# A change to a kernel

A Trainium2 kernel in raw Bass. Each change is traced through the code before it is run; then its result is given, and at the end why.

## The inputs

From the reference program:

~~~python
D_MODEL = 1024
BATCH = 1
SEQ = 1024
DEPTH = 2
GRID_W = 64
CTX_LEN = 256
EPS = 1e-6
NEG = -1e30
Q_BLOCK = 128
ROPE_DIM = 64
ROPE_THETA = 10000.0
A_HEADS = 8
A_KV_HEADS = 2
A_HEAD_DIM = ROPE_DIM
A_WINDOW = 128
B_HEADS = 4
B_HEAD_DIM = ROPE_DIM
C_HEADS = 4
C_Q_RANK = 256
C_KV_RANK = 128
C_NOPE_DIM = 128
C_ROPE_DIM = ROPE_DIM
C_V_DIM = 128
D_HEADS = 8
D_HEAD_DIM = 64
D_WIN_ROWS = 8
D_WIN_COLS = 16
MIX_EVEN = A_HEADS * A_HEAD_DIM + B_HEADS * 2 * B_HEAD_DIM
MIX_ODD = C_HEADS * C_V_DIM + D_HEADS * D_HEAD_DIM
EVEN_SPLITS = (A_HEADS * A_HEAD_DIM, A_KV_HEADS * A_HEAD_DIM, A_KV_HEADS * A_HEAD_DIM, B_HEADS * 2 * B_HEAD_DIM, B_HEADS * 2 * B_HEAD_DIM, B_HEADS * 2 * B_HEAD_DIM, MIX_EVEN)
ODD_SPLITS = (C_Q_RANK, C_KV_RANK, C_ROPE_DIM, D_HEADS * D_HEAD_DIM, D_HEADS * D_HEAD_DIM, D_HEADS * D_HEAD_DIM, MIX_ODD)
IN_EVEN = sum(EVEN_SPLITS)
IN_ODD = sum(ODD_SPLITS)
DEPTH_2 = 1
PLE_DIM = 256
HEAD_DIM = 64
ATTN_WIDTH = D_MODEL // 2
SSM_GROUP = 16
def setup_inputs(seed=0):
    out = dict(first_inputs(seed))
    for name, value in second_inputs(seed + 1).items():
        if name != "x":
            out[name + "_2"] = value
    return out
def setup_inputs(seed=0):
    import zlib
    import numpy as np
    out = dict(_drawn_inputs(seed))
    spreads = {}
    factors = {'ev_norm_g': 8.0,
     'ev_b_ada': 3.395,
     'ev_a_sink': 8.0,
     'ev_b_lambda': 8.0,
     'ev_b_subln_g': 8.0,
     'od_norm_g': 8.0,
     'od_b_ada': 4.978,
     'od_c_q_norm_g': 8.0,
     'od_c_kv_norm_g': 8.0,
     'od_d_rpb': 8.0,
     'final_norm_g': 3.056,
     'mix_norm_2': 8.0,
     'q_norm_2': 8.0,
     'k_norm_2': 8.0,
     'lambda_re_2': 64.0,
     'lambda_im_2': 55.016,
     'log_dt_2': 57.976,
     'b_re_2': 64.0,
     'b_im_2': 64.0,
     'c_re_2': 64.0,
     'c_im_2': 64.0,
     'b_glu_2': 40.836,
     'ple_norm_2': 64.0,
     'p_2': 2.893,
     'w_ple_gate_2': 4.329,
     'w_ple_proj_2': 2.895}
    for name, (base, spread) in spreads.items():
        noise = np.random.default_rng([zlib.crc32(name.encode()), seed]).standard_normal(out[name].shape)
        drawn = base * np.exp(spread * noise) if base else spread * noise
        out[name] = jnp.asarray(drawn.astype(out[name].dtype))
    for name, factor in factors.items():
        out[name] = (out[name] * factor).astype(out[name].dtype)
    return out
~~~

## The kernel

This version passes the check below. Parts that the changes do not touch are left out, as marked.

~~~python
import math
from contextlib import ExitStack
import numpy as np
import concourse.bass as bass
from concourse import mybir
F32 = mybir.dt.float32
ACT = mybir.ActivationFunctionType
ALU = mybir.AluOpType
AX_X = mybir.AxisListType.X
P = 128
D = 1024
KC = D // P
S = 1024
L = 256
NT = S // P
NTC = (S + L) // P
EPS = 1e-6
MASKED = -3e30
# ... lines 19 to 26 left out
def shape_constants():
# ... lines 28 to 37 left out
    window = np.where(np.abs(np.arange(384)[None] - P - p) <= 128, 0.0, MASKED)
    delta = p - (np.arange(1024)[None] - 7 * P)
    mult = dilated_multiplicity(delta)
# ... lines 41 to 48 left out
    grid = np.concatenate([add(np.tile(row_ok, (1, 3)) & col_ok), add(row_ok)], 1)
# ... lines 50 to 70 left out
    def bank(self, f):
        return self.tensor[:, self.banks[f % len(self.banks)], :]
    def wait_free(self, eng, f):
        if f >= len(self.banks):
            self.wait_drained(eng, f - len(self.banks))
    def wait_full(self, eng, f):
        eng.wait_ge(self.full, f + 1)
    def wait_drained(self, eng, f):
        eng.wait_ge(self.drained[self.side[f]], self.count[f])
# ... lines 80 to 83 left out
def build(nc, io, out):
    x, ctx_in = io["x"][0], io["ctx"][0]
    ctx = ExitStack()
    with ctx:
        def sb(name, n, dt=F32):
            return ctx.enter_context(nc.sbuf_tensor(name, [P, n], dt))
        def sem(name):
            return ctx.enter_context(nc.semaphore(name))
        dram = lambda name, shape: nc.dram_tensor(name, shape, F32, kind="Internal").ap()
# ... lines 93 to 101 stand in the diff
        y_ssm = dram("y_ssm", [S, 512])
        c_ordered = dram("c_ordered", [2, 2, 8, 16, 2, 64])
        end_weights = dram("end_weights", [P, 4096])
        out_weights = dram("out_weights", [2, P, 2304])
        rotations = dram("rotations", [P, 4096])
        toeplitz = dram("toeplitz", [16, 32, P])
        rpb_table = dram("rpb_table", [8, 8, 31, 24])
        hT = sb("hT", KC * (S + L))
        RQ = sb("RQ", 16384)
        RW = sb("RW", 2 * 4096)
        RP = sb("RP", 7168)
        RX = sb("RX", 3 * 1024)
# ... lines 114 to 116 left out
        cond = sb("cond", KC * 32)
# ... lines 118 to 120 left out
        gate = sb("gate", 2 * D)
        small = sb("small", 344)
        YR = sb("YR", 2 * 512)
        hT3 = hT[:, :].rearrange("p (k t) -> p k t", k=KC)
        def q_view(at, *shape):
            n = int(np.prod(shape))
            v = RQ[:, at:at + n]
            if len(shape) == 2:
                v = v.rearrange("p (a b) -> p a b", a=shape[0])
# ... lines 130 to 136 stand in the diff
        early = Ring(psum, [7], sem("first_modulation_full"), {"dve": sem("first_modulation_read")})
        s_first = sem("conditions_loaded")
# ... lines 139 to 174 left out
        s_scaled = sem("columns_scaled")
        s_rload = [sem(f"inverses{i}_loaded") for i in range(2)]
        s_inverse = {kind: sem(f"{kind}_sums_inverted") for kind in ACROSS}
        s_inverses = {kind: sem(f"{kind}_inverses_stored") for kind in ACROSS}
# ... lines 179 to 244 left out
        def new_weights(src, k, ncols, slot=None):
            if slot is None:
                slot = (len(slot_weights[0]) + len(slot_weights[1])) % 2
            before = slot_weights[slot][-1] if slot_weights[slot] else None
# ... lines 249 to 252 left out
        def kview(ap):
            return ap.rearrange("(k p) c -> p k c", p=P)
        def w_buf(n):
            w = weights[n]
            o, home = (w["slot"] % 2 * 4096, RW) if w["slot"] < 2 else ((w["slot"] - 2) * 4096, RQ)
            return home[:, o:o + w["k"] * w["c"]].rearrange("p (k c) -> p k c", k=w["k"])
# ... lines 259 to 285 left out
        def plan_groups(tiles, gain, modulated, by_columns=False):
# ... lines 287 to 289 left out
                g = {"tiles": tiles[at:at + n], "first": xn_count[0] + at, "after": None, "gain": gain, "mod": modulated,
                     "j": 1 if tiles[at] >= NT else 0, "by_columns": by_columns, "fills": [None] * KC, "planned": 0, "side": None}
# ... lines 292 to 309 left out
            r = {"kind": "norm", "tiles": [{"t": t, "x": new_x(), "rq": new_rms(), "xn": xn_count[0] + i}
                                           for i, t in enumerate(tiles)], "groups": gs, "jobs": jobs}
# ... lines 312 to 316 left out
        def plan_proj(src, k, ncols, kind, tiles, dst, side="dve", turns=0, lhs=None, gain=None, y=None, turned_by=None,
                      back=False, hooks=None, jobs={}, needs={}):
            n = new_weights(src, k, ncols)
            r = {"kind": kind, "w": n, "dst": dst, "turns": turns, "lhs": lhs or "h", "gain": gain, "y": y, "tiles": [],
                 "back": back}
# ... lines 322 to 335 left out
                r["tiles"].append(j)
# ... lines 337 to 376 left out
        def plan_seven(kind, src, tiles, dst, plain, pieces, sums_at, first_at, y=None, gain=None, back=False, turned_by=None):
            n = new_weights(src, KC, 512)
            turns = 0 if kind == "copy" else 4
            side = "dve" if kind == "rope" else "act"
            r = {"kind": kind, "w": n, "dst": dst, "turns": turns, "lhs": "h", "gain": gain, "y": y, "tiles": [], "back": back,
                 "plain": [], "seven": [], "slab": new_slab(n, pieces), "first_at": first_at}
            def tile(t):
                return {"t": t, "m": None, "hook": None, "jobs": [], "needs": None}
            def number_turn(j):
                if turns:
                    j["f"] = turn.new(turned_by or ("act" if j["t"] % 2 else "dve"))
                    j["st"] = new_stage(j["f"])
            if kind == "gate":
                first = len(y_free)
                y_free.extend([None] * len(tiles))
            for t in tiles[:plain]:
                j = tile(t)
                j["m"] = main.new(side)
                number_turn(j)
                r["plain"].append(j)
                r["tiles"].append(j)
            for t in tiles[plain::2]:
                a, b = tile(t), tile(t + 1)
                at = 2048 * (row_pairs[0] % 2)
                view = sums_at[:, at:at + 2048].rearrange("p (i k t) -> p i k t", i=4, k=4)
                q = new_quad(r["slab"], new_rows(hT3, t, t + 1, [view[:, i] for i in range(4)]))
                q["a"], q["b"] = a, b
                for j in (b, a) if kind == "qknorm" else ():
                    j["rq"] = new_rms()
                number_turn(b)
                number_turn(a)
                r["seven"].append(q)
                r["tiles"] += [a, b]
            if kind == "gate":
                y_free[first:] = [(s_stage, j["st"] + 1) for j in r["tiles"]]
            return r
        y_free = []
        gated_count, scaled_count = [0], [0]
        def plan_across(src, dst, columns, sums_at, first_at, y, inverse, context, back):
            n = new_weights(src, KC, 512)
            r = {"kind": "across", "w": n, "dst": dst, "context": [], "quads": [], "columns": [], "rows": [], "first_at": first_at,
                 "loads": [], "back": back}
            r["context"] = [main.new("act") for _ in range(4 if context else 0)]
            for g in range(2):
                r["columns"].append(new_columns(hT3[:, :, 512 * g:512 * g + 512], columns[g]))
            for b in range(2):
                block = [w_buf(n)[:, :, 256 * b + P * j:256 * b + P * j + P] for j in range(2)]
                at = 2048 * (row_pairs[0] % 2)
                view = sums_at[:, at:at + 2048].rearrange("p (i k t) -> p i k t", i=4, k=4)
                r["rows"].append(new_rows(None, *block, [view[:, j] for j in range(4)]))
                r["rows"][-1]["n"] = n
            def new_load(b, blocks, tok):
                gated_count[0] += 1
                y_free.append((s_gated, gated_count[0]))
                r["loads"].append({"g": len(y_free) - 1, "ready": gated_count[0], "y": y[:, b:b + blocks, tok], "blocks": blocks,
                                   "inverse": [inverse[2 * b + lane:2 * b + 2 * blocks:2, tok] for lane in range(2)]})
                return r["loads"][-1]
            r["context_loads"] = [new_load(b, 2, slice(S, S + L)) for b in (0, 2) if context]
            for g in range(2):
                for b in range(2):
                    q = new_quad(r["columns"][g], r["rows"][b])
                    q["halves"] = [(2 * b + j, g, new_load(2 * b + j, 1, slice(512 * g, 512 * g + 512))) for j in (1, 0)]
                    weights[n]["last"] = q["p3"]
                    r["quads"].append(q)
            r["gated"] = gated_count[0]
            return r
# ... lines 443 to 461 left out
        def plan_pairs(kind, pairs, scale, asides=()):
# ... lines 463 to 540 left out
            gs = plan_groups(tiles, gain, modulated, kind == "gated")
            for g in gs[1:] if kind == "gated" else ():
                g["side"] = "act"
            r = {"kind": kind, "w": ws, "yT": yT, "src": src, "dst": dst, "tiles": [], "groups": gs, "gated_here": False,
                 "jobs": planned([(place, gs[g], n) for place, g, n in schedule]), "pairs_out": [],
                 "slabs": [new_slab(n, p) for n, p in zip(ws, pieces)]}
            for i, t in enumerate(tiles):
                r["tiles"].append({"t": t, "m": [None, None], "x": new_x(), "xn": xn_count[0] + i, "rq": None, "rq2": None, "at": i,
                                   "turned": None})
            def turn_later(i):
                r["tiles"][i]["turned"] = [turn.new("dve"), turn.new("act")]
# ... lines 552 to 558 left out
                pair = {"at": p, "tiles": r["tiles"][2 * p:2 * p + 2], "quads": [None, None]}
                r["pairs_out"].append(pair)
                for name in ("rq", "rq2") if kind == "final" else ("rq",):
                    for j in pair["tiles"]:
# ... lines 563 to 568 left out
                        for i, j in enumerate(pair["tiles"]):
# ... lines 570 to 582 left out
        stages = []
        with_ctx, tokens = list(range(NTC)), list(range(NT))
# ... lines 585 to 600 left out
            r["tiles"] = [{"t": t, "m": main.new("dve"), "hook": None, "jobs": jobs.get(t, []), "now": now.get(t, []),
                           "needs": {4: gs[1], 8: gs[2]}.get(t)} for t in tiles]
            for j in r["tiles"]:
# ... lines 604 to 606 left out
                    r["tiles"][i]["f"] = turn.new("act")
                    r["tiles"][i]["st"] = new_stage(r["tiles"][i]["f"])
# ... lines 609 to 612 left out
        we = io["ev_w_in"][0]
        qaT, kaT, va = q_view(0, 4, 1280), q_view(5120, 2, 1280), q_view(7680, 10, 128)
        first_proj = plan_first(kview(we[:, 0:512]), with_ctx, qaT)
        stages += [first_proj,
                   plan_proj(kview(we[:, 512:768]), KC, 256, "kv_window", with_ctx, (kaT, va), turns=2)]
# ... lines 618 to 620 left out
        def short_first(k0, w):
            cuts = [0] + list(range(w % 512, w + 1, 512))
            return [{"at": a, "k0": k0 + a, "w": b - a, "add": None} for a, b in zip(cuts, cuts[1:]) if b > a]
        def banded_pieces(t, mask):
# ... lines 625 to 628 left out
            return local + [{"at": at, "k0": S, "w": L, "add": None}], tiles
        pairs = []
        for t in with_ctx:
            for hp in range(4):
                pieces, tiles = banded_pieces(t, lambda t, lo, hi: mask_window[:, (lo - t + 1) * P:(hi - t + 1) * P])
# ... lines 634 to 640 stand in the diff
        stages += [plan_seven(kind, kview(we[:, 768 + 512 * j:1280 + 512 * j]), with_ctx, dst_j, (2, 0, 0)[j], homes[j % 2],
                              RP[:, 0:4096], RQ[:, 15360:15616], turned_by="act")
                   for j, (kind, dst_j) in enumerate((("rope", qbT), ("rope", kbT), ("copy", vb)))]
        pairs = []
        for t in with_ctx:
            k0 = 0 if t < NT else S
            for h in range(4):
                pairs.append({"t": t, "hp": h, "first": h == 0, "last": h == 3, "pieces": short_first(k0, S + L - k0),
                              "key_tiles": list(range(k0 // P, NTC)),
                              "qk": [[(qbT[b:b + 64, h, t * P:(t + 1) * P], kbT[b:b + 64, h, :]) for b in (0, 64)]],
                              "v": vb, "vc": [128 * h], "y": 128 * h, "to": y_even[t * P:(t + 1) * P, 512:1024]})
# ... lines 652 to 663 stand in the diff
                v = hT3[:, :, S:S + L] if p == 1 else y[:, :, 256 * (p - 2):256 * (p - 1)]
                v = v.rearrange("p (k h) (q t) -> p h q k t", h=2, q=2)
                return [v[:, i // 2, i % 2] for i in range(4)]
# ... lines 667 to 669 left out
        stages.append(plan_out_pairs(io["ev_w_out"][0], with_ctx, yT, None, x_mid, "gated", 1, True,
                                     out_groups + [((4, 0, 2), 1, 2), ((4, 1, 0), 1, 2), ((4, 1, 1), 1, 2), ((4, 1, 2), 1, 2)],
                                     out_pieces, out_sums_at(yT)))
        out_even = stages[-1]
        wo = io["od_w_in"][0]
        qnT, knT, vm, kpT = q_view(0, 4, 1024), q_view(4096, 4, 1280), q_view(9216, 10, 512), RQ[:, 14336:15616]
        qpT = RX[:, 0:2048].rearrange("p (a b) -> p a b", a=2)
# ... lines 677 to 680 left out
        stages.append(plan_proj(kview(wo[:, 0:448]), KC, 448, "latent_in", with_ctx, (cqT, ckvT, kpT), turns=4,
# ... lines 682 to 684 left out
        stages.append(plan_direct(kview(wqb), 2, [192 * h for h in range(4)], S, qnT, rhs="cq"))
        stages.append(plan_proj(kview(wqb), 2, 768, "rope_part", tokens, qpT, turns=2, lhs="cq"))
        stages.append(plan_direct(kview(wkvb), 1, [256 * h for h in range(4)], S + L, knT, rhs="ckv"))
        stages.append(plan_proj(kview(wkvb), 1, 1024, "copy", with_ctx, vm, side="act", lhs="ckv"))
        pairs = []
        for t in tokens:
            for hp in range(2):
                pairs.append({"t": t, "hp": hp, "first": hp == 0, "last": hp == 1, "pieces": full_pieces(0, S + L),
                              "key_tiles": list(range(NTC)),
                              "qk": [[(qnT[:, 2 * hp + a, t * P:(t + 1) * P], knT[:, 2 * hp + a, :]) for a in range(2)],
                                     [(qpT[64 * a:64 * a + 64, hp, t * P:(t + 1) * P], kpT[64 * a:64 * a + 64, :])
                                      for a in range(2)]],
                              "v": vm, "vc": [256 * hp, 256 * hp + 128], "y": 256 * hp, "to": y_odd[t * P:(t + 1) * P, 0:512]})
        att_latent = plan_pairs("latent", pairs, 192 ** -0.5, [odd_rows])
        stages.append(att_latent)
        qdT, kdT, vd = q_view(0, 4, 1024), q_view(4096, 4, 1280), q_view(9216, 10, 512)
        columns = [[RQ[:, 9216 + 1024 * i:10240 + 1024 * i] for i in range(4)],
                   [RQ[:, 13312 + 1024 * i:14336 + 1024 * i] for i in range(3)] + [RP[:, 6144:7168]]]
        stages.append(plan_crossed([kview(wo[:, 448:960]), kview(wo[:, 960:1472])], [qdT, kdT], columns,
                                   [RP[:, c:c + 2048] for c in (0, 2048, 4096, 0)], RS[:, 768:1024]))
        stages.append(plan_seven("copy", kview(wo[:, 1472:1984]), with_ctx, vd, 2,
# ... lines 706 to 708 left out
        bias_tables = [[RX[:, 0:896], RX[:, 896:1792]], [RX[:, 1792:2688], RS[:, 1024:1920]]]
        def grid_bias(lane, hp):
            def table(t, lo, hi):
                b = bias_tables[hp % 2][lane]
                return b[:, 384:640] if t == 0 else b[:, 640:896] if t == NT - 1 else b[:, 0:384]
            return table
        pairs = []
        for hp in range(4):
            for t in tokens:
                pieces, tiles = banded_pieces(t, lambda t, lo, hi: [grid_bias(a, hp)(t, lo, hi) for a in range(2)])
# ... lines 719 to 732 stand in the diff
                                     out_pieces, out_sums_at(yT2)))
        out_odd = stages[-1]
# ... lines 735 to 740 left out
        stages += [prep,
                   plan_proj(kview(w2[:, 1024:1536]), KC, 512, "copy", tokens[:4], vl, side="act",
                             jobs=turns_mix, needs={0: gs[0]}),
                   plan_proj(kview(w2[:, 2048:2560]), KC, 512, "ssm_in", tokens, u_ssm, side="act", lhs="h8",
                             hooks={1: "c", 2: "end", 5: "toeplitz"}, needs={0: gs[1]}),
                   ] + [plan_seven(kind, kview(w2[:, c:c + 512]), ts, dst_j, 0, homes[j % 2], RP[:, 0:4096], YR[:, 0:256],
                                   gain=gain, turned_by="act")
                        for j, (kind, c, ts, dst_j, gain) in enumerate((("qknorm", 0, tokens, qT, 0), ("qknorm", 512, tokens, kT, 1),
                                                                        ("copy", 1024, tokens[4:], vl, None)))]
        mask_dilated = RM[:, 0:1024]
        pairs = []
        for t in tokens:
            for hp in range(4):
# ... lines 754 to 797 left out
        ple = {"kind": "ple", "w": [], "tiles": [], "pairs_ple": [], "slabs": [], "order": []}
        for j in range(2):
            n = new_weights(kview(io["w_ple_gate_2"][0][:, 512 * j:512 * j + 512]), KC, 512)
# ... lines 801 to 803 left out
        ple["tiles"] = [{"t": t, "x": new_x(), "fg": [None, None], "fp": [None, None], "jobs": [[], []]} for t in tokens]
        for p in range(4):
            pair = {"at": p, "tiles": ple["tiles"][2 * p:2 * p + 2], "quads": [None, None]}
# ... lines 807 to 811 left out
                    for i, j in enumerate(pair["tiles"]):
# ... lines 813 to 819 left out
                    for i in (1, 0):
                        pair["tiles"][i]["fp"][c] = main.new("dve")
                        ple["order"].append((2 * p + i, c))
# ... lines 823 to 829 stand in the diff
        def x_slot(i):
            if i % 4 < 3:
                return RX[:, (i % 4) * 1024:(i % 4 + 1) * 1024]
            if i < out_even["tiles"][0]["x"]:
                return gate[:, 0:1024]
# ... lines 835 to 850 left out
        def inverse_stage(i):
            return RX[:, 2048 + 512 * (i % 2):2560 + 512 * (i % 2)]
# ... lines 853 to 867 left out
        def stored_until(stage):
            n = [0, 0, 0, 0]
            for s in stages:
                if s["kind"] in ("gated", "final", "plain"):
                    for j in s["tiles"]:
# ... lines 873 to 885 left out
        last_window_scores = [s for s in all_stages if s["kind"] == "window"][0]["pairs"][-1]["pieces"][-1]["m"][1]
        last_norm = all_stages[1]["tiles"][-1]["xn"]
        row_m = RM[:, 0:1024]
        bank_o = psum[:, 7, :]
        def pair_turned(c):
# ... lines 891 to 897 stand in the diff
            return gate[:, 1024:1024 + 8 * NT]
        def inverse_rows(st):
            if st["kind"] == "window":
                return RQ[0:8 * NTC, 16208:16208 + P]
            return gate[0:8 * NT, 1088:1088 + P]
        def pair_block(st, b):
            if st["kind"] == "grid":
                return RQ[:, 14336 + 1024 * (b % 2):15360 + 1024 * (b % 2)]
            return YR[:, (b % 2) * 512:(b % 2 + 1) * 512]
        def normed_out(g, k, src):
            t0, n = g["tiles"][0] * P, len(g["tiles"]) * P
            if not g["by_columns"] or t0 >= S:
                return hT3[:, k, t0:t0 + n], src
            o = hT3[:, k, 0:S].rearrange("p (b r c) -> p r b c", b=8, r=16)[:, t0 // 64:(t0 + n) // 64]
# ... lines 912 to 949 left out
        def _(sp):
            row = lambda ap, n: ap.rearrange("(a n) -> a n", a=1).broadcast_to([P, n])
            for n in range(n_weights):
                w = weights[n]
                if w["before"] is not None:
                    (early if w["before"] in even_cols["w"] else main).wait_full(sp, weights[w["before"]]["last"])
# ... lines 956 to 961 left out
                if n == even_cols["w"][2]:
                    f = first_proj["w"]
                    sp.dma_start(w_buf(f)[:, 0:4, :], weights[f]["src"][:, 0:4, :]).then_inc(s_half, 16)
                if n == first_proj["w"]:
                    sp.dma_start(w_buf(n)[:, 4:KC, :], w["src"][:, 4:KC, :]).then_inc(s_w[w["slot"]], 16)
                else:
                    sp.dma_start(w_buf(n), w["src"]).then_inc(s_w[w["slot"]], 16)
# ... lines 969 to 973 left out
                j = ple["tiles"][i]
# ... lines 975 to 978 left out
                sp.wait_ge(s_final[r], 32 * len(range(r, len(ple["tiles"]), 4)))
        @block.gpsimd
        def _(gp):
# ... lines 982 to 995 left out
                    turn.wait_full(gp, out_mix["tiles"][i - 3]["turned"][1])
# ... lines 997 to 1020 left out
            for si, st in enumerate(stages):
                k = st["kind"]
                if k == "norm":
                    for j in st["tiles"]:
# ... lines 1025 to 1051 left out
                elif k in PAIRS:
# ... lines 1053 to 1056 left out
                        gp.wait_ge(s_xn, out_odd["tiles"][-1]["xn"] + 1)
# ... lines 1058 to 1066 left out
                    def build_tables(hp):
                        gp.wait_ge(s_raw, 256 * (hp + 1))
                        if hp >= 2:
                            main.wait_drained(gp, ps[8 * (hp - 2) + 7]["pieces"][-1]["m"][1])
# ... lines 1071 to 1082 left out
                    def sink_columns(u):
# ... lines 1084 to 1089 left out
                        gp.tensor_scalar(slots[:, 2 * (u["at"] % 3):2 * (u["at"] % 3) + 2, u["w"]],
                                         sink[:, 2 * u["hp"]:2 * u["hp"] + 2], 1.0, None, ALU.mult).then_inc(s_sink, 1)
# ... lines 1092 to 1104 left out
                    for at in range(len(ps) + late):
# ... lines 1106 to 1114 left out
                        if k in HALVES and k not in ACROSS:
                            main.wait_drained(gp, u["back"])
# ... lines 1117 to 1122 left out
                        gp.dma_start(u["to"], src).then_inc(s_ystore[b % 2], 16)
                        y_stored[b % 2] += 16
                        if k == "grid" and u["hp"] + 2 < 4:
                            build_tables(u["hp"] + 2)
                    if k in ACROSS:
                        main.wait_drained(gp, st["inverses"])
                        gp.dma_start(inverses[k], inverse_rows(st)).then_inc(s_inverses[k], 16)
# ... lines 1130 to 1133 left out
                elif k == "across":
                    def load_columns(e):
                        g, i = e["g"], e["ready"] - 1
# ... lines 1137 to 1145 left out
                    for at, e in enumerate(st["loads"]):
                        g, i = e["g"], e["ready"] - 1
                        y_loaded[0] += 1
                        gp.wait_ge(s_yload[g % 4], 16 * (g // 4 + 1))
                        gp.wait_ge(s_rload[i % 2], 32 * (i // 2 + 1))
                        gp.tensor_tensor(y_stage(g), y_stage(g), inverse_stage(i), ALU.mult).then_inc(s_scaled, 1)
                        if at + 2 < len(st["loads"]):
                            gp.wait_ge(s_scaled, e["ready"])
                            load_columns(st["loads"][at + 2])
                elif k == "gate":
                    for j in st["tiles"]:
                        g = y_loaded[0]
                        y_loaded[0] += 1
# ... lines 1159 to 1163 left out
                        if stages[si + 2]["kind"] == "final" and t == 3:
                            load_ssm_parameters()
                elif k in ("gated", "final", "plain"):
# ... lines 1167 to 1174 left out
                    if k == "gated":
                        gp.wait_ge(s_mod, 3)
# ... lines 1177 to 1183 stand in the diff
                    for i in range(4):
                        load_x(ts[i], src_of(ts[i]))
# ... lines 1186 to 1197 left out
                elif k == "ssm":
                    main.wait_drained(gp, last_dil["back"])
# ... lines 1200 to 1219 left out
                    gp.dma_start(wglu, kview(io["w_glu_2"][0])).then_inc(s_wglu, 16)
# ... lines 1221 to 1225 left out
                    load_y_and_gate(out_mix["tiles"][0])
                    gp.dma_start(p_nat, io["p_2"][0, 0].rearrange("(t p) c -> p t c", p=P)).then_inc(s_p, 16)
                    store_gate(st["gates"][12])
                    for j in out_mix["tiles"][1:3]:
                        load_y_and_gate(j)
                    gp.dma_start(w_proj, kview(io["w_ple_proj_2"][0])).then_inc(s_pw, 16)
# ... lines 1232 to 1234 left out
                    ts = st["tiles"]
                    for i, j in enumerate(ts):
                        if i < 4:
                            gp.wait_ge(s_xn, out_mix["tiles"][4 + i]["xn"] + 1)
# ... lines 1239 to 1242 left out
        def _(pe):
# ... lines 1244 to 1258 left out
                    for i in range(len(g["tiles"])):
# ... lines 1260 to 1278 left out
            def seven_products(p, spots):
# ... lines 1280 to 1291 left out
                pe.wait_ge(s_weight_sums, slab["ready"])
                pe.wait_ge(s_row_sums, rows["ready"])
# ... lines 1294 to 1396 left out
                for j in st["tiles"][:4]:
# ... lines 1398 to 1404 left out
                for j in st["tiles"]:
# ... lines 1406 to 1414 left out
                        turn_stage(st, st["tiles"][i])
# ... lines 1416 to 1424 left out
            for si, st in enumerate(stages):
# ... lines 1426 to 1433 left out
                    unturned = (st, st["tiles"][-1])
                    later += [(turn, j["f"]) for j in st["tiles"][-2:]] + [(main, st["tiles"][-1]["m"])]
                elif k in ("gated", "final", "plain"):
                    pending += later
                    later.clear()
                    ts = st["tiles"]
# ... lines 1440 to 1445 left out
                                last = pe.transpose(turn.bank(f)[:, b * P:(b + 1) * P], y_tile(j["at"])[:, c0:c0 + P], ident[:, :])
# ... lines 1447 to 1457 left out
                    for pair in st.get("pairs_out", []):
                        if pair["at"] == (0 if k == "final" else 1):
                            settle()
                        for c in range(2):
                            if pair["at"]:
# ... lines 1463 to 1467 left out
                                    for j in pair["tiles"]:
                                        for f in j["turned"]:
                                            turn.wait_drained(pe, f)
# ... lines 1471 to 1477 stand in the diff
                                if st["gated_here"]:
                                    for ft in j["turned"] if c == 0 else ():
                                        turn.wait_drained(pe, ft)
                                    yT = product_turned(i)
                                else:
                                    yT = st["yT"][:, :, j["t"] * P:(j["t"] + 1) * P]
                                main.wait_free(pe, f)
                                for kk in range(KC):
                                    last = pe.matmul(main.bank(f), yT[:, kk, :],
                                                     w_buf(st["w"][c])[:, kk, :], start=kk == 0, stop=kk == KC - 1)
                                main.written(last)
                                for x in carried:
                                    turn_stage(*x)
                                    pending.append((turn, x[1]["f"]))
# ... lines 1492 to 1496 left out
                elif k == "crossed":
                    settle()
                    wait_weights(pe, st["w"][1])
                    for b, f in enumerate(st["context"]):
                        main.wait_free(pe, f)
                        for kk in range(KC):
                            last = pe.matmul(main.bank(f)[:, 0:L], w_buf(st["w"][1])[:, kk, b * P:(b + 1) * P], hT3[:, kk, S:S + L],
                                             start=kk == 0, stop=kk == KC - 1)
# ... lines 1505 to 1509 left out
                elif k == "across":
# ... lines 1511 to 1572 left out
                        pending.append((turn, st["tiles"][-3]["f"]))
# ... lines 1574 to 1601 left out
                        fs = [(main, st["tiles"][-1]["m"])]
# ... lines 1603 to 1606 left out
                elif k in PAIRS:
# ... lines 1608 to 1630 left out
                        for i, (lane, at, _) in enumerate(ch["tiles"]):
# ... lines 1632 to 1634 left out
                    def pair_values(u, chunks):
# ... lines 1636 to 1638 left out
                        for ch in u["turns"][chunks]:
                            ch["ring"].wait_drained(pe, ch["f"])
                            for i, (lane, at, kt) in enumerate(ch["tiles"]):
                                p_t = pair_turned(ch["c"])[:, i * P:(i + 1) * P]
                                vc = u["vc"][lane]
                                first, final = at == 0, at == n_last * P
# ... lines 1645 to 1651 left out
                    def turn_back(u):
                        pe.wait_ge(s_ot, u["g"] + 1)
                        main.wait_free(pe, u["back"])
# ... lines 1655 to 1674 left out
                    if k in HALVES:
# ... lines 1676 to 1687 left out
                        if k in ACROSS:
                            pair_values(ps[-1], slice(None))
                            pe.wait_ge(s_inverse[k], 1)
                            main.wait_free(pe, st["inverses"])
# ... lines 1692 to 1698 left out
                    for i, u in enumerate(ps):
                        before = ps[i - 1] if i else None
# ... lines 1701 to 1722 left out
                elif k == "ssm":
# ... lines 1724 to 1759 left out
                    for q in range(4):
# ... lines 1761 to 1767 left out
                        for r in rs:
                            for j in range(2):
                                for two, f in enumerate(fills):
                                    p64 = slice(64 * two, 64 * two + 64)
                                    final = r == rs[-1] and j == 1
# ... lines 1773 to 1809 left out
                                for j in pair["tiles"][::-1]:
# ... lines 1811 to 1813 left out
                            for j in pair["tiles"]:
# ... lines 1815 to 1830 left out
        def vector_ssm_prep(dve, st, step, sig, drained, mark):
# ... lines 1832 to 1839 left out
            mag, mag8, sn, cs = sp16[10], sp16[11], sp16[12], sp16[13]
# ... lines 1841 to 1933 left out
        def vector_ssm(dve, st, step, sig, drained, fence, mark):
# ... lines 1935 to 1939 left out
            main.wait_drained(dve, last_dil["back"])
# ... lines 1941 to 1984 left out
        def _(dve):
# ... lines 1986 to 2042 left out
                    n = len(g["tiles"]) * P
# ... lines 2044 to 2220 left out
            def out_pairs(st, product, product_out):
                plain, ts_ = st["gated_here"], st["tiles"]
                final = st["kind"] == "final"
# ... lines 2224 to 2233 left out
                    for j in pair["tiles"]:
# ... lines 2235 to 2239 left out
                        for j in pair["tiles"]:
# ... lines 2241 to 2244 left out
                    for j in pair["tiles"]:
# ... lines 2246 to 2256 left out
                    a, b = pair["tiles"]
# ... lines 2258 to 2262 left out
                            for i, j in enumerate(pair["tiles"]):
# ... lines 2264 to 2302 left out
                    for j in pair["tiles"]:
# ... lines 2304 to 2351 left out
            for si, st in enumerate(stages):
                k = st["kind"]
                if k == "norm":
                    for j in st["tiles"][:4]:
# ... lines 2356 to 2368 left out
                    for j in st["tiles"][4:8]:
# ... lines 2370 to 2381 left out
                        drained(turn, dve.tensor_copy(product_turned(j["at"])[:, 0:4, :].rearrange("p k t -> p (k t)"), turn.bank(f)), f)
                    out_pairs(st, product, product_out)
                elif k == "crossed":
# ... lines 2385 to 2390 left out
                    for b in (1, 3):
                        f = st["context"][b]
                        main.wait_full(dve, f)
                        drained(main, dve.tensor_copy(st["dst"][1][:, b, S:S + L], main.bank(f)[:, 0:L]), f)
# ... lines 2395 to 2403 left out
                elif k == "across":
# ... lines 2405 to 2409 left out
                    def gated_columns_of(b, g, e, so):
                        dve.wait_ge(s_scaled, e["ready"])
# ... lines 2412 to 2417 left out
                    for i, q in enumerate(st["quads"]):
# ... lines 2419 to 2443 left out
                        if i == 0:
                            for n, e in enumerate(st["context_loads"]):
                                for f in st["context"][2 * n:2 * n + 2]:
                                    main.wait_drained(dve, f)
                                dve.wait_ge(s_scaled, e["ready"])
# ... lines 2449 to 2463 left out
                    for j in st["tiles"]:
# ... lines 2465 to 2476 left out
                            norm_tile(first_norm["tiles"][8])
# ... lines 2478 to 2480 left out
                            norm_tile(first_norm["tiles"][9])
                elif k in PROJ:
# ... lines 2483 to 2551 left out
                    if "seven" in st:
# ... lines 2553 to 2555 left out
                        across = stages[si + 1] if stages[si + 1]["kind"] == "across" else None
# ... lines 2557 to 2583 left out
                elif k in PAIRS:
# ... lines 2585 to 2594 left out
                    def minima(u, lane, c):
# ... lines 2596 to 2598 left out
                        if k == "grid" and u["first"] and c == 0:
                            dve.wait_ge(s_tables, u["hp"] + 1)
# ... lines 2601 to 2628 left out
                            n = len(ch["tiles"]) * P
                            drained(ring, dve.tensor_copy(pair_turned(ch["c"])[:, 0:n], ring.bank(ch["f"])[:, 0:n]), ch["f"])
                    def divide(u):
# ... lines 2632 to 2636 left out
                        if u["at"] >= 3:
                            if k in HALVES:
                                main.wait_drained(dve, ps[u["at"] - 3]["back"])
# ... lines 2640 to 2648 left out
                    def pair_y(u):
# ... lines 2650 to 2667 left out
                        main.wait_full(dve, u["back"])
                        o = pair_block(st, u["block"])[:, u["y"]:u["y"] + P].rearrange("p (l c) -> p l c", l=2)
                        r = recips[:, u["at"] % 3, :].unsqueeze(2).broadcast_to([P, 2, HD])
                        drained(main, tt(o, main.bank(u["back"])[:, 0:P].rearrange("p (l c) -> p l c", l=2), r, ALU.mult), u["back"])
# ... lines 2672 to 2712 left out
                    for i, u in enumerate(ps):
                        before = ps[i - 1] if i else None
# ... lines 2715 to 2751 left out
                        a, b = pair["tiles"]
                        for c in range(2):
                            if p == 0:
                                for i, j in enumerate(pair["tiles"]):
# ... lines 2756 to 2780 left out
        def _(act):
# ... lines 2782 to 2799 left out
                    n = len(g["tiles"]) * P
# ... lines 2801 to 2896 left out
            for si, st in enumerate(stages):
# ... lines 2898 to 2903 left out
                    for j in st["tiles"][:4]:
# ... lines 2905 to 2910 left out
                    for j in st["tiles"][4:9]:
# ... lines 2912 to 3046 left out
                elif k in PAIRS:
# ... lines 3048 to 3072 left out
                    def pair_outputs(u):
# ... lines 3074 to 3086 left out
                        if u["at"] >= 2:
                            main.wait_full(act, ps[u["at"] - 2]["back"])
# ... lines 3089 to 3123 left out
                    for i, u in enumerate(ps):
                        before = ps[i - 1] if i else None
# ... lines 3126 to 3193 left out
def kernel(**inputs):
# ... lines 3195 to 3198 left out
    for name, a in list(inputs.items()) + list(shape_constants().items()):
        a = np.ascontiguousarray(a)
        arrays[f"in_{name}"] = a
        io[name] = nc.dram_tensor(f"in_{name}", a.shape, mybir.dt.from_np(a.dtype), kind="ExternalInput").ap()
# ... lines 3203 to 3206 left out
~~~

## The check

Each version is built for the chip and then run in the instruction-level simulator with its race detector on. The run must end, and the outputs must be finite and agree with the reference within bounds. A version can fail by a data race, a semaphore race, a deadlock, NaN or inf, wrong values, a read of memory that it has not written, or a refusal by the build. The simulator fills memory that was never written with NaN and refuses most reads of bytes that still belong to an earlier tile.

## Change 1, to the kernel above

~~~diff
--- before.py
+++ after.py
@@ -93,9 +93,9 @@
         x_mid = dram("x_mid", [S + L, D])
         x_out = dram("x_out", [S, D])
         x_mix = dram("x_mix", [S, D])
-        y_window = dram("y_window", [P, 4, S + L])
-        inverse_window = dram("inverse_window", [8, S + L])
         y_even = dram("y_even", [S + L, D])
+        y_grid = dram("y_grid", [P, 4, S])
+        inverse_grid = dram("inverse_grid", [8, S])
         y_odd = dram("y_odd", [S, D])
         y_dil = dram("y_dil", [S, 512])
         gate_2 = dram("gate_2", [S, D])
@@ -130,7 +130,7 @@
             return v
         psum = ctx.enter_context(nc.psum_tensor("psum", [P, 8, 512], F32))
         HALVES = ("window", "grid", "dilated")
-        ACROSS = ('window',)
+        ACROSS = ('grid',)
         divided = [0]
         main = Ring(psum, [0, 1, 2, 3, 4], sem("main_full"), {"act": sem("main_read_act"), "dve": sem("main_read_dve")})
         turn = Ring(psum, [5, 6], sem("turn_full"), {"act": sem("turn_read_act"), "dve": sem("turn_read_dve")})
@@ -634,7 +634,7 @@
                 pairs.append({"t": t, "hp": hp, "first": hp == 0, "last": hp == 3, "pieces": pieces, "key_tiles": tiles,
                               "qk": [[(qaT[64 * a:64 * a + 64, hp, t * P:(t + 1) * P], kaT[64 * a:64 * a + 64, hp // 2, :])
                                       for a in range(2)]],
-                              "v": va, "vc": [64 * (hp // 2)] * 2, "y": 128 * hp, "to": y_window[:, :, t * P:(t + 1) * P]})
+                              "v": va, "vc": [64 * (hp // 2)] * 2, "y": 128 * hp, "to": y_even[t * P:(t + 1) * P, 0:512]})
         stages.append(plan_pairs("window", pairs, HD ** -0.5, [even_rows]))
         qbT, kbT, vb = q_view(0, 4, 1280), q_view(5120, 4, 1280), q_view(10240, 10, 512)
         homes = [[RX[:, 1024 * i:1024 * i + 1024] for i in range(3)], [RP[:, 4096 + 1024 * i:5120 + 1024 * i] for i in range(3)]]
@@ -652,12 +652,10 @@
         att_diff = plan_pairs("diff", pairs, HD ** -0.5, [odd_cols])
         stages.append(att_diff)
         yT = q_view(0, 8, 1280)
-        at = lambda home, *cs: [home[:, c:c + 1024] for c in cs]
-        columns = [at(RQ, 10240, 11264, 12288, 13312), at(RQ, 14336, 15360) + at(RX, 0, 1024)]
+        pieces = [[RQ[:, c:c + 1024] for c in cs] for cs in ((10240, 11264, 12288), (13312, 14336, 15360))]
         gate_homes = RP[:, 2048:6144], RP[:, 6144:6400]
-        stages.append(plan_across(kview(we[:, 2304:2816]), yT[:, 0:4, :], columns, *gate_homes, y_window, inverse_window, True, False))
-        stages.append(plan_seven("gate", kview(we[:, 2816:3328]), with_ctx, yT[:, 4:8, :], 0, at(RQ, 10240, 11264, 12288),
-                                 *gate_homes, (y_even, 512), gain="subln"))
+        stages += [plan_seven("gate", kview(we[:, 2304 + 512 * j:2816 + 512 * j]), with_ctx, yT[:, 4 * j:4 * j + 4, :],
+                              (2, 0)[j], pieces[j], *gate_homes, (y_even, 512 * j), gain=(None, "subln")[j]) for j in range(2)]
         first_group = [((4, 1), 0, 2), ((5, 0), 0, 2), ((5, 1), 0, 2), ((6, 0), 0, 2)]
         def out_sums_at(y):
             def at(p):
@@ -719,14 +717,15 @@
                 pairs.append({"t": t, "hp": hp, "first": t == 0, "last": t == NT - 1, "pieces": pieces, "key_tiles": tiles,
                               "qk": [[(qdT[64 * a:64 * a + 64, hp, t * P:(t + 1) * P], kdT[64 * a:64 * a + 64, hp, :])
                                       for a in range(2)]],
-                              "v": vd, "vc": [128 * hp, 128 * hp + 64], "y": 128 * t,
-                              "to": y_odd[:, 512 + 128 * hp:640 + 128 * hp].rearrange("(t p) c -> p t c", p=P)})
+                              "v": vd, "vc": [128 * hp, 128 * hp + 64], "y": 128 * t, "to": y_grid[:, hp, :]})
         att_grid = plan_pairs("grid", pairs, HD ** -0.5)
         stages.append(att_grid)
         yT2 = q_view(0, 8, 1024)
-        pieces = [[RQ[:, c:c + 1024] for c in cs] for cs in ((8192, 9216, 11264), (12288, 13312, 14336))]
-        stages += [plan_seven("gate", kview(wo[:, 1984 + 512 * j:2496 + 512 * j]), tokens, yT2[:, 4 * j:4 * j + 4, :],
-                              (2, 0)[j], pieces[j], *gate_homes, (y_odd, 512 * j), back=True) for j in range(2)]
+        at = lambda home, *cs: [home[:, c:c + 1024] for c in cs]
+        columns = [at(RX, 0, 1024) + at(RQ, 12288, 13312), at(RQ, 14336, 8192, 9216, 11264)]
+        stages.append(plan_seven("gate", kview(wo[:, 1984:2496]), tokens, yT2[:, 0:4, :], 2, at(RQ, 8192, 9216, 11264),
+                                 *gate_homes, (y_odd, 0), back=True))
+        stages.append(plan_across(kview(wo[:, 2496:3008]), yT2[:, 4:8, :], columns, *gate_homes, y_grid, inverse_grid, False, True))
         out_pieces = [[RQ[:, c:c + 1024] for c in cs] for cs in ((8192, 9216, 11264), (12288, 13312, 14336))]
         out_groups = [((2, 1, 0), 0, 2), ((2, 1, 1), 0, 2), ((2, 1, 2), 0, 2), ((3, 0, 2), 0, 2)]
         stages.append(plan_out_pairs(io["od_w_out"][0], tokens, yT2, x_mid, x_out, "final", 2, False, out_groups,
@@ -823,7 +822,7 @@
         stages.append(ple)
         all_stages = stages
         n_weights = len(weights)
-        gated_until = {s["kind"]: before["gated"] for before, s in zip(stages, stages[2:]) if before["kind"] == "across"}
+        gated_until = {s["kind"]: before["gated"] for before, s in zip(stages, stages[1:]) if before["kind"] == "across"}
         block = ctx.enter_context(nc.Block())
         def xn_slot(i):
             return RP[:, (i % 7) * 1024:(i % 7 + 1) * 1024]
@@ -891,7 +890,7 @@
             return RP[:, 5120 + c % 4 * 512:5632 + c % 4 * 512]
         def pair_out(g):
             return RS[:, 768 + P * (g % 2):768 + P * (g % 2) + P]
-        inverses = {"window": inverse_window.rearrange("h (t q) -> (h t) q", q=P)}
+        inverses = {"grid": inverse_grid.rearrange("h (t q) -> (h t) q", q=P)}
         def sums_of(st):
             if st["kind"] == "window":
                 return RQ[:, 16128:16128 + 8 * NTC]
@@ -1177,7 +1176,7 @@
                         gp.dma_start(cos_t[:, :], io["k_cos_columns"]).then_inc(s_rope, 16)
                         gp.dma_start(sin_t[:, :], io["k_sin_columns"]).then_inc(s_rope, 16)
                     if k == "final":
-                        main.wait_drained(gp, att_grid["pairs"][-1]["back"])
+                        main.wait_drained(gp, att_grid["inverses"])
                         gp.dma_start(row_m, io["final_norm_g"].rearrange("(a n) -> a n", a=1).broadcast_to([P, D])).then_inc(s_mask, 16)
                     ts = st["tiles"]
                     gp.wait_ge(s_xn, ts[0]["xn"])
@@ -1471,7 +1470,14 @@
                                 seven_products(pair["quads"][c], turn_some)
                                 continue
                             wait_weights(pe, st["w"][c])
+                            ahead = 0
                             if c == 0 and k in gated_until:
+                                for i, j in enumerate(pair["tiles"]):
+                                    main.wait_free(pe, j["m"][c])
+                                    for kk in range(4):
+                                        pe.matmul(main.bank(j["m"][c]), st["yT"][:, kk, j["t"] * P:(j["t"] + 1) * P],
+                                                  w_buf(st["w"][c])[:, kk, :], start=kk == 0, stop=False)
+                                ahead = 4
                                 pe.wait_ge(s_gated, gated_until[k])
                             for i, j in enumerate(pair["tiles"]):
                                 f = j["m"][c]
~~~

### Trace

1. Hunks in order.
 - Hunk 1: DRAM `y_window`, `inverse_window` leave; `y_grid` [P,4,1024] and `inverse_grid` [8,1024] arrive.
 - Hunk 2: `ACROSS` becomes `('grid',)`.
 - Hunk 3: window pairs store to `y_even[..., 0:512]`.
 - Hunk 4: the even gate becomes two `plan_seven("gate")` stages, pieces RQ 10240..16384.
 - Hunk 5: grid pairs store to `y_grid[:, hp, :]`. The second odd gate becomes `plan_across` over RX 0..2048 and RQ 8192, 9216, 11264, 12288, 13312, 14336.
 - Hunk 6: `gated_until` pairs `stages` with `stages[1:]`.
 - Hunk 7: `inverses` is keyed by grid.
 - Hunk 8: `row_m` waits on `att_grid["inverses"]`.
 - Hunk 9: PE issues four early matmuls per tile of a pair before the `s_gated` wait, and sets `ahead`.

2. Names. Is a removed name still read? The printed users of `inverses` index `inverses[k]` only under `if k in ACROSS`, so k is "grid", which exists. `y_window` and `inverse_window` have no printed reader left. `at` is redefined before `columns` in the odd part. `gate_homes` is still defined in the even part. Names close.

3. Window to `y_even`. The destination is 128 rows by 512 columns, and the pairs carry "y" 0, 128, 256, 384. `pair_block` for window is YR, 512 wide. With window outside ACROSS, the printed turn-back path divides into `[:, u["y"]:u["y"]+P]`, which has tokens on partitions. The gate stage j=0 loads `(y_even, 0)` and j=1 loads `(y_even, 512)`. Both halves have a writer: window for 0:512 and diff for 512:1024. The gain is None for j=0 and "subln" for j=1, as the half demands. Plain tiles are 2 for j=0: 10 tiles minus 2 leaves 8, in four quads; j=1 has 10 tiles in five quads. No odd tile remains.

4. Even gate memory. `yT` covers RQ 0..10240. Pieces are 10240, 11264, 12288 and 13312, 14336, 15360, the last ending at 16384, the size of RQ. They are disjoint from `yT` and each other. They overlap `vb` (10240..15360), which is read until diff ends; the guard on slab writes is in lines left out.

5. Grid to `y_grid`. "y" is 128*t for t 0..7, so a block is [P,1024] and `pair_block` for grid is 1024 wide at RQ 14336 or 15360. `y_grid[:, hp, :]` is [P,1024], the same element count. Across the partitions it holds the 128 features of head pair hp. The loads read `y[:, b:b+1, 512g:512g+512]`, with b = 2b'+j, the same head-pair index. The inverse rows are `inverse[2b+lane : 2b+2 : 2, tok]`, one row per lane, heads 0..7. Layout agrees. The form of `src` is in left-out lines.

6. Inverses. `sums_of` gives `gate[:, 1024:1088]` and `inverse_rows` gives `gate[0:64, 1088:1216]`. The DRAM view `"h (t q) -> (h t) q"` has 8*8 = 64 rows of 128. Shapes agree. The printed gp line waits `main.wait_drained(gp, st["inverses"])` before the store.

7. `gated_until`. The stages are gate, across, final, so `zip(stages, stages[1:])` gives {"final": gated}. With context False there are 8 loads, so the count is 8 and `s_gated` reaches 8. The even across is gone, so no offset is left over. The gp test `stages[si + 2]["kind"] == "final"` still holds for the remaining odd gate, so the SSM parameters are loaded once.

8. Early matmuls. Pair 0 is the plain one and c is 0. They read `st["yT"][:, 0:4]`, written by the preceding gate stage's turns. For "final", `settle()` runs at pair 0 before this block, and `pending += later` came earlier, so those drains are awaited. The other half, kk 4..7, is not touched before `pe.wait_ge(s_gated, 8)`. The weights are awaited by `wait_weights` just above.

9. Is `ahead` used? The unchanged loop reads `for kk in range(KC)` with `start=kk == 0`. For tile 0 PE thus runs kk 0..3 early, then kk 0..7 again. Does the sum count kk 0..3 twice? By the Trainium skill's "PSUM — Partial Sum Buffer", a matmul that opens a group clears the written bits of its bank and overwrites, so the second kk=0 discards the early partial. The sum comes from eight products. Tile 1 sits in its own bank, so its early group is not disturbed. The cost is eight wasted matmuls.

10. Can the double `wait_free` hang? It needs fill f-5 drained, for two neighbouring fills of a five-bank ring. The older fills are across products already issued by PE; their drains need gp scaling and DVE or ACT work, none of it waiting for these new fills. No cycle.

11. RX reuse. Final loads x into RX 0, 1024 and 2048. `columns[0]` holds RX 0..2048 and serves g=0, the first two quads. Load 7 reuses the y slot of load 3, whose `y_free` is `s_gated` 4, reached after those two quads. gp waits for load 7's data before its last multiply, so RX 0..2048 is finished reading when gp goes on.

12. `inverse_stage(6)` and `(7)` are RX 2048..3072, which is also an x slot. The last multiplies on gp have no printed `s_scaled` wait after them (`at + 2 < len` is false for 6 and 7). Does the x load overtake them? Issue order is not completion, and some of the lines between `elif k in (...)` and `load_x` are left out. This stays open and carries most of the risk.

13. RQ 14336 and the slabs. Column sums at 14336 follow the store of hp 2, and `columns[1]` shares 8192, 9216, 11264 with the gate slab and out pieces. Their guards are in left-out lines; no printed line contradicts them.

14. `row_m` wait. The inverses fill follows `pair_values(ps[-1])` on PE, so all mask reads precede it. Closed.

15. The values hold on every printed path. The riskiest new accesses are the early matmuls, closed by `settle()` and the restart at kk=0, and the RX 2048 reload, whose guard is not printed. The forecast is a pass, with a data race on that reload or on the column homes as the main alternative.

Verdict before the run: it passes the check (chance of passing: 66 in 100).

### Result

The version failed with a data race.

~~~text
RaceCondition: Single-core race (core 0)
WRITE(RX) without proper synchronization with prior op READ(RX) which is Pool instruction #313, but this WRITE is only synchronized with Pool instructions through #309. The current op is SDMA packets on SWDGE queue 0 (qPoolDynamic) engines 0,1,2,3,4,5,6,7,8,9,10,11,12,13,14,15 (#215 on engine 0).
Prior Instruction I-673 :  PL TensorTensor wait:S[inverses0_loaded]>=128 out=[dt.float32@RP_set+1024:[[7168, 128], [1, 512]]] in=[dt.float32@RP_set+1024:[[7168, 128], [1, 512]], dt.float32@RX_set+2048:[[3072, 128], [1, 512]]] op=AluOpType.mult  update:S[columns_scaled]++1
Current Instruction I-689 :  PL DMACopy wait:S[x_tile2_stored]>=48 out=[dt.float32@RX_set+2048:[[3072, 128], [1, 1024]]] in=[dt.float32@x_mid_set+262144:[[1024, 128], [1, 1024]]] queue=qPoolDynamic mode=Copy oob_is_err=True cce_op=AluOpType.bypass single_packet=False ant_dge_precooked=False  update:S[x_tile2_loaded]+=16
~~~

## Trying a fix

Step 12 found it. The prior multiply waits `inverses0_loaded` >= 128, hence i = 6, and reads RX 2048; the current load writes RX 2048..3072. Multiply 7 reads RX 2560 and is equally unguarded. gp must reach `s_scaled` 8, which is `st["gated"]`, before leaving the across branch.

~~~diff
--- before.py
+++ after.py
@@ -1152,4 +1152,5 @@
                             gp.wait_ge(s_scaled, e["ready"])
                             load_columns(st["loads"][at + 2])
+                    gp.wait_ge(s_scaled, st["gated"])
                 elif k == "gate":
                     for j in st["tiles"]:
~~~

There are eight loads, and each multiply raises `s_scaled` once, so the wait for 8 is reachable and covers both inverse stages before any x load of the final stage. Both multiplies are issued before the wait, so it adds no cycle. The remaining risk is a fault hidden behind the first: a column home in RQ, or the repeated early matmuls, which restart at kk 0 and should keep the sums right. A pass is likely. Chance of passing: 81 in 100.

The patched version stopped with an error in the simulator.

~~~text
RuntimeError: I-9447: start=True matmul into psum clears the has_written bits of its PSUM bank on partitions 0-127 while an accumulation group is still open there (no stop=True yet): that group's next start=False matmul would overwrite its partial sums instead of accumulating
~~~

### A second try, on top of the first

The race on RX is gone, so the first try held; a second fault that it hid now shows. The message names a `start=True` matmul over an open group in its bank. Change 1 opens such a group for each tile in the early loop, kk 0 to 3, with `start=kk == 0, stop=False`, and sets `ahead = 4`. The later loop still runs `for kk in range(KC)`, so its kk = 0 issues `start=True` again into the same `main.bank(f)`, since `f` is `j["m"][c]`. Step 9 saw the repeat and judged only the sum, which comes out right; the simulator refuses the restart itself. The product loop has to continue the group with kk 4 to 7 and close it at kk 7. Starting it at `ahead` does so; where `ahead` is 0 nothing changes.

~~~diff
--- before.py
+++ after.py
@@ -1490,5 +1490,5 @@
                                     yT = st["yT"][:, :, j["t"] * P:(j["t"] + 1) * P]
                                 main.wait_free(pe, f)
-                                for kk in range(KC):
+                                for kk in range(ahead, KC):
                                     last = pe.matmul(main.bank(f), yT[:, kk, :],
                                                      w_buf(st["w"][c])[:, kk, :], start=kk == 0, stop=kk == KC - 1)
~~~

Each early group now receives kk 4 to 7 with `start` false and closes at kk 7, so its eight products are summed once and no open group is restarted. The two tiles of a pair use different banks, so neither start clears the other's bits. The repeated `wait_free` asks for the same count and passes. A later race in the final stage, over the RQ pieces or `gate`, could still be hidden. A pass is likely. Chance of passing: 85 in 100.

The patched version passed the check.

The patched version passed; it was not run on a chip. The runs confirm the RX race, then the open group, and the two patches together cure both. The wait also stands before the final stage's loads into RX 0 and 1024, which this race does not concern. That the two tiles of the pair have different banks rests on lines left out, and the passing run is consistent with it. The second `wait_free` on the early pair remains, redundant and harmless. No run tested the other hunks alone.

## Why change 1 failed

The rule for the race comes from the Trainium skill's GPSIMD page: completion gates whatever waits on the instruction's semaphore; it does not hold back the next Pool instruction.

The second rule is the simulator's, for matmuls such as these: a group opened by `start=True` is closed by `stop=True` before another start clears its bank on the same partitions.

On a chip (not run), whether x could land while a slower core still reads is not settled here.

The trace in hindsight. Step 12 reached the right place, multiplies 6 and 7 with "no printed `s_scaled` wait after them", then left it open, and step 15 forecast a pass.

The printed code shows what changed. Before, the even across stage was followed by a gate stage on Pool. Its loads likely reuse y slots whose `y_free` entries are `(s_gated, ...)`, and DVE waits on `s_scaled` before gating. That likely ordered the last multiplies before the x loads of "gated"; the waits of Pool's gate branch are in lines left out. The move places across directly before "final" and removes that shelter. Neither step 11 nor step 12 compared the two successors. Step 11 treats RX 0..2048 only and stops just short of the third x slot.

Step 9 is right about the sum: the restart at kk = 0 discards the early products. It went wrong in counting only wasted matmuls as the cost, because the simulator refuses a start over an open group, as the second run showed. Step 15 carries the same error where it calls the early matmuls closed by the restart at kk=0. The patched version continues each group from `ahead`. Step 7 holds: across and final are adjacent, so `gated_until` names the right stage.

To carry over. When a stage moves to stand before a different successor, take the last trips of its loop, list those whose completion the issuing engine waits on, directly or through another engine, and check the successor's first writes against the buffers that the other trips read or write, and its first reads against those that they write. When a change issues part of an accumulation early, check also that the later loop continues the group and does not reopen it: a right sum is not enough.
